# A change to a kernel

A Trainium2 kernel in raw Bass. Each change is traced through the code before it is run; then its result is given, and at the end why.

## The inputs

From the reference program:

~~~python
D_MODEL = 1024
BATCH = 1
SEQ = 256
DEPTH = 2
N_EVEN = (DEPTH + 1) // 2
N_ODD = DEPTH // 2
EPS = 1e-6
LRU_WIDTH = D_MODEL // 2
LRU_BLOCKS = 8
LRU_BLOCK = LRU_WIDTH // LRU_BLOCKS
CONV_W = 4
LRU_C = 8.0
FOX_HEADS = 8
FOX_HEAD_DIM = (D_MODEL // 2) // FOX_HEADS
FOX_WIDTH = FOX_HEADS * FOX_HEAD_DIM
Q_BLOCK = 128
EVEN_SPLITS = [LRU_WIDTH, 2 * LRU_WIDTH, 2 * LRU_WIDTH + FOX_WIDTH, 2 * LRU_WIDTH + 2 * FOX_WIDTH, 2 * LRU_WIDTH + 3 * FOX_WIDTH]
EVEN_IN = 2 * LRU_WIDTH + 3 * FOX_WIDTH + FOX_HEADS
GLA_HEADS = 4
GLA_DK = (D_MODEL // 2) // GLA_HEADS
GLA_DV = D_MODEL // GLA_HEADS
GLA_RANK = 16
GLA_TAU = 16.0
GLA_CHUNK = 64
GLA_KW = GLA_HEADS * GLA_DK
GLA_VW = GLA_HEADS * GLA_DV
ODD_SPLITS = [GLA_KW, 2 * GLA_KW, 2 * GLA_KW + GLA_VW, 2 * GLA_KW + 2 * GLA_VW]
ODD_IN = 2 * GLA_KW + 2 * GLA_VW + GLA_RANK
D_FF = 2816
N_EXPERTS = 8
TOP_K = 2
D_FF_EXPERT = 3584
N_MIXERS = 4
GROUP_W = D_MODEL // N_MIXERS
HEAD_DIM = 64
FFN_RESID = 0.5
SC_WIDTH = 3
def setup_inputs(seed=0):
    out = dict(first_inputs(seed))
    for name, value in second_inputs(seed + 1).items():
        if name != "x":
            out[name + "_2"] = value
    return out
def setup_inputs(seed=0):
    import zlib
    import numpy as np
    out = dict(_drawn_inputs(seed))
    spreads = {}
    factors = {'ev_ga_b': 8.0,
     'ev_gx_b': 8.0,
     'ev_f_b': 84.68,
     'od_gate_b': 8.159,
     'rk_k_a_2': 32.498,
     'od_head_norm': 2.757}
    for name, (base, spread) in spreads.items():
        noise = np.random.default_rng([zlib.crc32(name.encode()), seed]).standard_normal(out[name].shape)
        drawn = base * np.exp(spread * noise) if base else spread * noise
        out[name] = __import__('jax').numpy.asarray(drawn.astype(out[name].dtype))
    for name, factor in factors.items():
        out[name] = (out[name] * factor).astype(out[name].dtype)
    return out
~~~

## The kernel

This version passes the check below. Parts that the changes do not touch are left out, as marked.

~~~python
import math
from contextlib import ExitStack
import concourse.bass as bass
from concourse import mybir
F32 = mybir.dt.float32
F32R = mybir.dt.float32r
ALU = mybir.AluOpType
ACT = mybir.ActivationFunctionType
AX = mybir.AxisListType
P = 128
S = 256
TT = S // P
D = 1024
KT = D // P
# ... lines 15 to 46 left out
def build(nc, A, out):
    ctx = ExitStack()
    with ctx:
        ctx.enter_context(nc.allow_non_contiguous_dma(reason="small parameter rows"))
# ... lines 51 to 102 left out
        XHI, XLO = X2[:, :, 0, :], X2[:, :, 1, :]
# ... lines 104 to 119 left out
        ROWS = sb("rows", [P, 3, P])
# ... lines 121 to 144 left out
        BANKS = ctx.enter_context(nc.psum_tensor("bank", [P, 8, 512], F32))
        BANK = [BANKS[:, i, :] for i in range(8)]
# ... lines 147 to 152 left out
        hid_ready gate_lo gate_sum gate_ready up_lo rx_mm rx_made hid_made h_ready y_ready ssq_ready root_of_ssq y_ssq y_gained y_mean root_of_y diag_ready tp_ready xhi_ready x_ready ident_ready first_tp first_ready consts_ready cols_tp cols_ready
# ... lines 154 to 156 left out
        conv_ready gates_mm sig_ready aexp_ready lru_ready evhi_ready pn_ready root_in root_ready spx_ready spe_ready small_ready cum_ready cumev_ready
# ... lines 158 to 189 left out
            rows_of(f"mix_pre{l}", vec(A["mix_pre_g_2"][l]), 0)
            rows_of(f"ffn2_pre{l}", vec(A["ffn2_pre_g_2"][l]), 0)
        rows_of("head_norm", vec(A["od_head_norm"][0]), 0)
        rows_of("lam", vec(A["ev_lambda"][0]), 0)
        rows_of("conv_w", A["ev_conv_w"][0].rearrange("t (k p) -> (t k) p", p=P), 0)
        rows_of("conv_b", vec(A["ev_conv_b"][0]), 0)
        rows_of("ga_b", vec(A["ev_ga_b"][0]), 0)
        rows_of("gx_b", vec(A["ev_gx_b"][0]), 0)
        for l in range(2):
            for n, src in (("sc_conv_w", None), ("rk_mu", None), ("rk_w0", None), ("rk_a0", None), ("rk_k_k", None),
                           ("rk_k_a", None), ("rk_r_k", None), ("rk_ln_w", None), ("rk_ln_b", None),
                           ("cm_conv_w", None), ("cm_conv_b", None), ("cm_ln_w", None), ("cm_ln_b", None)):
                a = A[n + "_2"][l]
                if n in ("sc_conv_w", "cm_conv_w"):
                    a = a.rearrange("t (k p) -> (t k) p", p=P)
                elif n == "rk_r_k":
                    a = a.rearrange("(k x) d -> k (x d)", x=2)
                else:
                    a = vec(a)
                rows_of(f"{n}{l}", a, 1 + l)
        rows_of("gate_b", vec(A["od_gate_b"][0]), 1)
        FIRST_ROWS, FIRST_COLS = SIL[0:KT, 0, 0:P], SIL[:, 1, 0:KT]
        def col(name, i=0):
            if name == "norm_mix0":
                return FIRST_COLS[:, i:i + 1]
            tile, r = row_at[name]
            return COLS[:, tile, r + i:r + i + 1]
        def colr(name, n):
            tile, r = row_at[name]
            return COLS[:, tile, r:r + n]
        c = Carve()
        GA, GX = c(4, P), c(4, P)
        FB = c(8)
        EV_KEEP = c.at
        XR = c(4, S + 4)
        YR, Q, KZ = c(4, S), c(4, S), c(8, S)
        V = c(2, 512)
        XC, RG, IG, AE, TH = c(4, S), c(4, S), c(4, S), c(4, S), c(4, S)
        FLT = c(S, parts=8)
        SPX, SPE, SPN, SPR, SPS, SPP, SP = (c(20) for _ in range(7))
        c.at += -(ARENA_AT // 4 + c.at) % 128
        CTQ, CTK = (nc.alloc_sbuf_tensor_at(name, [P, S], F32R, offset=ARENA_AT + 4 * (c.at + at))
                    for name, at in (("ctq", 0), ("ctk", S)))
        CTH = nc.alloc_sbuf_tensor_at("cth", [P, 8, S], F32R, offset=ARENA_AT + 4 * (ARENA_W - 2 * D))
        c.at += 2 * S
        EYER, MASKR = (nc.alloc_sbuf_tensor_at(name, [P, P], F32R, offset=ARENA_AT + 4 * (c.at + at))
                       for name, at in (("eyer", 0), ("maskr", P)))
        c.at += 2 * P
        LFP = c(TT, P)
        HEAD = c(8)
# ... lines 240 to 246 stand in the diff
        RTP = [nc.alloc_sbuf_tensor_at(f"rt{part}", [P, KT, NE], F32R, offset=ARENA_AT + 4 * (c.at + i * KT * NE))
               for i, part in enumerate(("hi", "lo"))]
        c.at += 2 * KT * NE
        LOGT = c(S, parts=NE)
        c.at += (XHI_AT - ARENA_AT - 4 * c.at) % 512 // 4
        MOE_OVER = c.at
        OQ, OK, OV, OG = c(4, S), c(4, S), c(2, D), c(2, D)
        LRT = c(S, parts=16)
        GXX, GE, BC_, EB, ENB = c(4, S), c(4, S), c(4, S), c(4, S), c(4, S)
        KSR = c(2, 512)
        SCT = c(2, 512)
        ST = c(4, 256)
        MOE_END = c.at
        GATES = c(TT, NE)
        LOGITS, TOP, EQ1, EQ2 = c(TT, NE), c(TT, NE), c(TT, NE), c(TT, NE)
        GSM = c(TT, 8)
        SDEC = c(4, 4)
        ON = ARENA[:, MOE_OVER:MOE_OVER + 2 * D].rearrange("p (t d) -> p t d", t=TT)
        MSK, POS = c(TT, NE), c(TT, NE)
        FLAG = c(8)
        FLAG_I = FLAG[0:1, 0:1].bitcast(mybir.dt.int32)
        over = [MOE_OVER]
        def rounded(name, *dims):
            n = math.prod(dims)
            t_ = nc.alloc_sbuf_tensor_at(name, [P, *dims], F32R, offset=ARENA_AT + 4 * over[0])
            over[0] += n
            assert over[0] <= MOE_END
            return t_
        XG = [[rounded(f"xg{b}{part}", KT, 2 * P) for part in ("hi", "lo")] for b in range(2)]
        PSEL = rounded("psel", TT, NE, P)
        PSELT = rounded("pselt", NE, S)
        YEH, YEL = rounded("yeh", D), rounded("yel", D)
        HNH, HNL = ([part[:, 4 * t:4 * t + 4, :] for t in range(TT)] for part in (XHI, XLO))
        SILG, HIDG, HIDGHI, HIDGLO = (x[:, :, :].rearrange("p a b -> p (a b)") for x in (SIL, HID, HIDHI, HIDLO))
        c.at = over[0] = MOE_OVER
        DSIL, DHID = c(TT, GW), c(TT, GW)
        over[0] = c.at
        DHIDHI, DHIDLO = rounded("dhidhi", TT, GW), rounded("dhidlo", TT, GW)
        N_GROUPS = NE * GROUPS
        def m_chunk(G, i):
            return MOE["c0"] + (i if G == 0 else 12 * G - 4 + i)
        c = Carve(ARENA_W)
        UPW = c(256)
        SGW = c(4, P)
        SGB = c(P, parts=4)
        SGG, SGBB = c(256), c(256)
        ID2 = c(64)
        GB, GC, XA = c(2, S), c(2, S), c(2, S + 4)
        UU, VR = c(2, S), c(2, S)
        Z1, Z2 = c(2, S), c(2, S + 32)
# ... lines 297 to 347 left out
        def _(sp):
# ... lines 349 to 356 left out
            def rows(w, at_):
# ... lines 358 to 361 left out
            for ph in plan:
# ... lines 363 to 367 left out
                elif ph["kind"] == "out":
                    for i, kt in enumerate(ph.get("order", range(KT))):
                        load(c0 + i, (c0 + i) % RING, rows(ph["w"], kt * P))
                elif ph["kind"] == "moe":
                    for G in range(N_GROUPS + 1):
# ... lines 373 to 379 left out
                        if G > 0:
                            e, g = divmod(G - 1, GROUPS)
                            for j in range(4):
                                c_ = m_chunk(G, (8 if G < N_GROUPS else 0) + j)
                                load(c_, c_ % RING, rows(ph["w2"][e], g * GW + j * P))
                else:
# ... lines 386 to 394 left out
                    load(c0 + 4, (c0 + 4) % RING, rows(w2, 0))
                    with sp.Fori(1, F // 2) as i:
                        b = c0 + 6 * i - 1
                        w13(0, 2 * i, b, c0 + 5)
                        load(b + 2, (c0 + 7) % RING, rows(w2, (2 * i - 1) * P))
                        w13(0, 2 * i + 1, b + 3, c0 + 8)
                        load(b + 5, (c0 + 10) % RING, rows(w2, (2 * i) * P))
                    load(c0 + 3 * F - 1, (c0 + 3 * F - 1) % RING, rows(w2, (F - 1) * P))
# ... lines 403 to 411 left out
        def _(pool):
# ... lines 413 to 455 left out
            for c in range(2):
                b = slice(64 * c, 64 * c + 64)
                link(nc.gpsimd.tensor_copy(MASKS[b, 6, :], IDENT[b, b]))
                link(nc.gpsimd.tensor_tensor(MASKS[b, 7, :], UPPER[b, b], IDENT[b, b], ALU.subtract))
# ... lines 460 to 509 left out
        def _(pe):
# ... lines 511 to 516 left out
            def x_wait(first, kt):
                if first:
                    pe.wait_ge(s["x_ready"], nxt("x_ready"))
            def unit(ph, u, lo=0, hi=KT, banks=None, bank_unused=False):
                row, n, pieces = ph["units"][u]
                q = ph["q0"] + u
                if lo == 0 and not bank_unused:
                    wait(pe, "bank_free", q if banks else q - 1)
                for i, _, k0, kn in pieces:
                    c_ = ph["c0"] + i
                    wh, wl = (w[:, c_ % RING, 0:kn * n].rearrange("p (k n) -> p k n", k=kn) for w in (WHI, WLO))
                    for kt in range(max(k0, lo), min(k0 + kn, hi)):
# ... lines 529 to 532 left out
                        for t in range(TT if row else 1):
                            for a, (w, x) in enumerate(((wh, XHI), (wh, XLO), (wl, XHI))):
# ... lines 535 to 543 left out
            def up(c_, slot, q, qb, first, n):
                wait(pe, "bank_free", q - 1)
                for half in range(2):
# ... lines 547 to 554 left out
                    def by_low(start, stop):
                        for kt in range(KT):
                            mm_ = mm(bank[:, 0:S], wl[:, kt, :], XHI[:, kt, :], start=(start and kt == 0),
                                     stop=(stop and kt == KT - 1), skip_group_check=True)
                        return mm_
                    if first and half == 0:
                        for kt in range(KT):
                            pe.wait_ge(s["xhi_ready"], nxt("xhi_ready"))
                            mm(bank[:, 0:S], wl[:, kt, :], XHI[:, kt, :], start=(kt == 0), stop=False,
                               skip_group_check=True)
                            pe.wait_ge(s["x_ready"], nxt("x_ready"))
# ... lines 566 to 612 left out
            def moe_dense():
                def up(c_, slot, prior):
                    if not (isinstance(prior, int) and prior == 0):
                        pe.wait_ge(s["m_hidlo"], 2 * prior)
                    for i in range(8):
                        pe.wait_ge(s["lo_ready"], c_ + i + 1)
                        wh, wl = halves(slot + i)
                        for kk in range(2):
                            kt = 2 * (i % 4) + kk
                            for t in range(TT):
                                ts = slice(t * P, (t + 1) * P)
                                for a, (x, w) in enumerate(((XHI, wh), (XHI, wl), (XLO, wh))):
# ... lines 625 to 664 left out
            def moe_sparse():
# ... lines 666 to 675 left out
                def combine(bank, e, t, h):
                    hs = slice(h * 512, (h + 1) * 512)
# ... lines 678 to 700 left out
                def up_half(G, half):
                    e = G // GROUPS
                    xh, xl = XG[(e // 2) % 2]
                    slots = slice((e % 2) * P, (e % 2 + 1) * P)
# ... lines 705 to 828 left out
            def even_mixer(pr, ou):
                q0 = pr["q0"]
                def u(k, lo=0, hi=KT):
                    unit(pr, k, lo, hi)
# ... lines 833 to 846 left out
                pe.wait_ge(s["small_ready"], 1)
                mm(BANK[2][:, 0:P], LFP[:, 0, :], UPPER[:, :], start=True, stop=True)
                mm(BANK[2][:, P:S], LFP[:, 0, :], ONES[:, :], start=True, stop=False)
                mm(BANK[2][:, P:S], LFP[:, 1, :], UPPER[:, :], start=False, stop=True).then_inc(s["cum_ready"], 1)
                for k in range(6, 10):
                    u(k)
                pe.wait_ge(s["cols_ready"], 1)
                pe.wait_ge(s["conv_ready"], 1)
                for w, b in ((GA, 4), (GX, 6)):
                    for i in range(4):
                        last = mm(BANK[b + i // 2][:, (i % 2) * S:(i % 2 + 1) * S], w[:, i, :], XC[:, i, :],
                                  start=True, stop=True)
                    last.then_inc(s["gates_mm"], 1)
                for k in range(10, 13):
                    u(k)
                pe.wait_ge(s["loads_done"], 16 * N_LOADS)
                pe.wait_ge(s["consts_ready"], 2)
                pe.wait_ge(s["sig_ready"], 8)
                turn_columns(1, 3)
                x_at = nxt("x_ready", KT) - KT
                def out_part(kt, t):
                    c_ = ou["c0"] + kt
                    if t == 0:
                        wait(pe, "lo_ready", c_ + 1)
                        pe.wait_ge(s["x_ready"], x_at + kt + 1)
                    wh, wl = WHI[:, c_ % RING, :], WLO[:, c_ % RING, :]
                    for a, (x, w) in enumerate(((XHI, wh), (XHI, wl), (XLO, wh))):
                        for h in range(2):
                            last = mm(YB[t][h][:, :], x[:, kt, t * P:(t + 1) * P], w[:, h * 512:(h + 1) * 512],
                                      start=(kt == 0 and a == 0), stop=(kt == KT - 1 and a == 2))
                    if t == TT - 1:
                        last.then_inc(s["chunk_used"], 1)
                    elif kt == KT - 1:
                        last.then_inc(s["y_ready"], 1)
                def scores(v):
                    h, t = v // 2, v % 2
                    n = (t + 1) * P
                    wait(pe, "prob_ready", v - 1)
                    wait(pe, "bank_free", pr["q0"] + 12 + 2 * (h // 2))
                    mm(BANK[2 + t][:, 0:n], CTH[:, h, t * P:(t + 1) * P], CTK[:, 0:n], start=True, stop=False,
                       skip_group_check=True)
                    mm(BANK[2 + t][:, t * P:n], EYER[:, :], MASKR[:, :], start=False, stop=False, skip_group_check=True)
                    mm(BANK[2 + t][:, 0:n], Q[:, h // 2, t * P:(t + 1) * P], KZ[:, h, 0:n],
                       start=False, stop=True, skip_group_check=True).then_inc(s["score_ready"], 1)
                def turn_probs(v):
                    t = v % 2
                    pe.wait_ge(s["pn_ready"], v + 1)
                    wait(pe, "probt_copied", v - 1 if v <= 8 else v)
                    bank = BANK[4 + t] if v < 8 else BANK[1]
                    for b in range(t + 1):
                        last = tr(bank[:, b * P:(b + 1) * P], PR[:, t, b * P:(b + 1) * P], IDENT[:, :])
# ... lines 898 to 909 stand in the diff
                scores(0)
                scores(1)
                u(13)
                for v in range(16):
                    if v == 0:
                        u(14)
                        pe.wait_ge(s["cols_ready"], 2)
                    elif v < 7:
                        u(15 + (v - 1) // 2, (v - 1) % 2 * KT // 2, ((v - 1) % 2 + 1) * KT // 2)
                    elif v > 7:
                        if v == 8:
                            pe.wait_ge(s["probt_copied"], 8)
                        if v == 12:
                            pe.wait_ge(s["x_ready"], x_at + 6)
                        out_part((v - 8) % 4, (v - 8) // 4)
                    if v + 2 < 16:
                        scores(v + 2)
                    turn_probs(v)
                    if v:
                        values(v - 1)
                out_part(4, 0)
                values(15)
                out_part(4, 1)
                for kt in range(5, KT):
                    for t in range(TT):
                        out_part(kt, t)
            def odd_mixer(pr, ou):
                q0 = pr["q0"]
                def u(k, lo=0, hi=KT, banks=None):
                    unit(pr, k, lo, hi, banks)
                u(0)
                u(1)
                pe.wait_ge(s["bank_free"], q0 + 1)
                pe.wait_ge(s["router_ready"], 32)
                for i in range(4):
                    last = mm(BANK[6 + i // 2][:, (i % 2) * S:(i % 2 + 1) * S], GW2[:, i * P:(i + 1) * P], LRT[:, :],
                              start=True, stop=True)
                last.then_inc(s["gate_mm"], 1)
                for k in range(2, 9):
                    u(k)
                unit(pr, 9, bank_unused=True)
                pe.wait_ge(s["kdec_ready"], 1)
                for t in range(TT):
                    for h in range(4):
                        last = tr(BANK[6 + t][:, h * P:(h + 1) * P], GXX[:, h, t * P:(t + 1) * P], IDENT[:, :])
                last.then_inc(s["kstp_ready"], 1)
                pe.wait_ge(s["bank_free"], q0 + 9)
                for t in range(TT):
                    for h in range(4):
                        last = mm(BANK[t][:, h * P:(h + 1) * P], ENB[:, h, t * P:(t + 1) * P],
                                  EB[:, h, t * P:(t + 1) * P], start=True, stop=True)
# ... lines 961 to 1011 left out
                x_at = nxt("x_ready", KT) - KT
                for kt in range(KT):
# ... lines 1014 to 1019 left out
                    pe.wait_ge(s["x_ready"], x_at + kt + 1)
                    wh, wl = WHI[:, c_ % RING, :], WLO[:, c_ % RING, :]
                    for t in range(TT):
                        for a, (x, w) in enumerate(((XHI, wh), (XHI, wl), (XLO, wh))):
# ... lines 1024 to 1029 left out
            def router():
                for kt in range(KT):
                    pe.wait_ge(s["x_ready"], nxt("x_ready"))
                    for a, (w, x) in enumerate(((0, XHI), (1, XHI), (0, XLO))):
# ... lines 1034 to 1047 left out
            def hybrid(l, pr, ou):
                R = range
                q0 = pr["q0"]
                def u(k, lo=0, hi=KT):
                    unit(pr, k, lo, hi)
                def heads(h):
                    return 64 * (h % 2), h // 2, slice(h * P, (h + 1) * P), slice(h * 64, (h + 1) * 64)
# ... lines 1055 to 1092 left out
                def block(c):
                    return slice(64 * c, 64 * c + 64)
                def pairs(lh, rh, n, whole):
                    for par in R(2):
# ... lines 1097 to 1099 left out
                        for t in R(TT):
                            for hp in R(2):
# ... lines 1102 to 1105 left out
                                else:
                                    for c in R(2):
                                        ts = slice(t * P + 64 * c, t * P + 64 * c + 64)
# ... lines 1109 to 1214 left out
                def chunk(n):
                    return n // 2, slice(64 * (n % 2), 64 * (n % 2) + 64)
# ... lines 1217 to 1265 left out
                for n in R(1, 4):
                    for h in R(4):
                        o, i, _, _ = heads(h)
                        ts = slice(n * 64, (n + 1) * 64)
# ... lines 1270 to 1278 left out
                for pos, kt in enumerate(MIX_ORDER):
# ... lines 1280 to 1300 left out
                    for t in R(TT):
                        for a, (x, w) in enumerate(((XHI, wh), (XHI, wl), (XLO, wh))):
# ... lines 1303 to 1339 left out
        def _(act):
# ... lines 1341 to 1344 left out
            def split_hi(c_, slot, n=1024):
# ... lines 1346 to 1348 left out
                nc.scalar.copy(WHI[:, slot, 0:n], RAW[:, slot, 0:n]).then_inc(s["hi_ready"], 1)
# ... lines 1350 to 1371 left out
            def gain(name):
                for b in range(4):
                    act.wait_ge(s["tp_ready"], nxt("tp_ready"))
                    for j in range(2):
                        kt = 2 * b + j
                        af(XHI[:, kt, :], BANK[4 + b][:, j * S:(j + 1) * S], ACT.Copy, scale=col(name, kt))\
                            .then_inc(s["xhi_ready"], 1)
            def ffn(ph, m=0, T=None, n=S):
# ... lines 1380 to 1391 left out
                def gate_lo(t_, m_):
                    b = (qs + t_) % 2
                    act.wait_ge(s["chunk_used"], cs + (3 * t_ if t_ else 1) + 6 * m_)
                    nc.scalar.copy(GATE_LO[:, b, :], BANK[2 * b][:, S:2 * S]).then_inc(s["gate_lo"], 1)
                def up_lo(t_, m_):
                    b = (qs + t_) % 2
                    act.wait_ge(s["chunk_used"], cs + (3 * t_ + 1 if t_ else 2) + 6 * m_)
                    nc.scalar.copy(UP_LO[:, b, :], BANK[2 * b + 1][:, S:2 * S]).then_inc(s["up_lo"], 1)
# ... lines 1400 to 1425 left out
            def moe_dense():
# ... lines 1427 to 1432 left out
                def turned(n):
                    for t in range(TT):
                        act.wait_ge(s["d_tp"], 2 * n + t + 1)
                        nc.scalar.copy(DHIDHI[:, t, :], BANK[t][:, :]).then_inc(s["m_hidhi"], 1)
                act.wait_ge(s["hnl_ready"], TT)
                for b in range(4):
                    act.wait_ge(s["m_tp"], b + 1)
                    for j in range(2):
                        kt = 2 * b + j
                        af(XHI[:, kt, :], BANK[4 + b][:, j * S:(j + 1) * S], ACT.Copy, scale=col("norm_ffn1", kt))\
# ... lines 1443 to 1465 left out
            def moe_sparse():
                naux = [0]
                def aux(G, half):
                    e, g = divmod(G, GROUPS)
                    u = 2 * (g - 1) + half
                    if g in (1, 2):
                        naux[0] += 1
                        if e == 0:
                            act.wait_ge(s["aux_mm"], naux[0])
                            nc.scalar.copy(PSELT[:, 2 * u:2 * u + 2, :],
                                           BANK[7][:, :].rearrange("p (e n) -> p e n", e=2)).then_inc(s["aux_free"], 1)
                    elif g >= 3 and e % 2 == 1 and e < NE - 1:
                        naux[0] += 1
                        if u < 8:
                            act.wait_ge(s["aux_mm"], naux[0])
                            nc.scalar.copy(XG[((e + 1) // 2) % 2][0][:, 2 * (u - 4):2 * (u - 4) + 2, :],
                                           BANK[7][:, :].rearrange("p (k n) -> p k n", k=2))\
                                .then_inc(s["aux_free"], 1)
                def hidden_hi(G):
                    act.wait_ge(s["m_tp"], G + 1)
                    nc.scalar.copy(HIDGHI, BANK[6][:, :]).then_inc(s["m_hidhi"], 1)
# ... lines 1487 to 1497 left out
                def expert_out(e, used):
                    act.wait_ge(s["chunk_used"], used)
                    for h in range(2):
                        nc.scalar.copy(YEH[:, h * 512:(h + 1) * 512], BANK[4 + h][:, :]).then_inc(s["yeh_ready"], 1)
                top[0] = MOE["c0"] + LEAD
                for u in range(4):
                    act.wait_ge(s["rows_done"], u + 1)
                    nc.scalar.copy(XG[0][0][:, 2 * u:2 * u + 2, :],
# ... lines 1506 to 1517 left out
                nc.scalar.copy(YEH[:, 0:512], BANK[4][:, :]).then_inc(s["yeh_ready"], 1)
                act.wait_ge(s["chunk_used"], m_chunk(N_GROUPS, 3) + 1)
                nc.scalar.copy(YEH[:, 512:1024], BANK[5][:, :]).then_inc(s["yeh_ready"], 1)
                load_root()
                ahead(m_chunk(N_GROUPS, 3), LEAD, end)
            def post(ph):
                for t in range(TT):
# ... lines 1525 to 1528 left out
                    for h in range(2):
                        if h:
                            act.wait_ge(s["y_gained"], nxt("y_gained", 2) - 1)
                        af(XLO[:, 4 * t + 2 * h:4 * t + 2 * h + 2, :], YB[t][h][:, :].rearrange("p (a b) -> p a b", a=2),
                           ACT.Square, scale=ROOT_D[t] if ph["kind"] == "ffn" else D ** -0.5,
                           accum_out=STAT[:, 4 + 2 * h + t:5 + 2 * h + t]).then_inc(s["y_ssq"], 1)
                        if t == TT - 1:
                            act.wait_ge(s["y_mean"], nxt("y_mean"))
                            af(STAT[:, 18 + h:19 + h], STAT[:, 8 + h:9 + h], ACT.Sqrt).then_inc(s["root_of_y"], 1)
            def even_mixer(pr, ou):
                c0, q0, oc = pr["c0"], pr["q0"], ou["c0"]
                def evict(u, dst, func, scale=1.0):
                    act.wait_ge(s["chunk_used"], c0 + u + 4)
                    act.wait_ge(s["bank_free"], q0 + u)
                    af(dst, BANK[(q0 + u) % 2][:, 0:S], func, scale=scale).then_inc(s["bank_free"], 1)
                def evict_keys(u):
                    act.wait_ge(s["chunk_used"], c0 + u + 4)
                    act.wait_ge(s["bank_free"], q0 + u)
                    for x in range(2):
                        last = af(KZ[64 * x:64 * x + 64, u - 11 + x, :], BANK[(q0 + u) % 2][64 * x:64 * x + 64, 0:S], ACT.Copy)
                    last.then_inc(s["bank_free"], 1)
                for i in range(5):
                    ahead(c0 + i)
                act.wait_ge(s["chunk_used"], c0 + 5)
                act.wait_ge(s["bank_free"], q0 + 1)
                for t in range(TT):
                    last = nc.scalar.copy(V[:, t, :], row_bank(q0 + 1, 512, t))
                last.then_inc(s["bank_free"], 1)
                ahead(c0 + 5)
                ahead(c0 + 6)
                act.wait_ge(s["spx_ready"], 1)
                af(SPE[:, :], SPN[:, :], ACT.Exp).then_inc(s["spe_ready"], 1)
                ahead(c0 + 7)
                ahead(c0 + 8)
                for i in range(4):
                    ahead(c0 + 9 + i)
                    evict(6 + i, YR[:, i, :], ACT.Gelu_apprx_tanh)
                for n, (g, name, b) in enumerate(((RG, "ga_b", 4), (IG, "gx_b", 6))):
                    act.wait_ge(s["gates_mm"], n + 1)
                    for i in range(4):
                        af(g[:, i, :], BANK[b + i // 2][:, (i % 2) * S:(i % 2 + 1) * S], ACT.Sigmoid,
                           bias=col(name, i)).then_inc(s["sig_ready"], 1)
                ahead(c0 + 13)
                evict(10, Q[:, 0, :], ACT.Copy, 64 ** -0.5)
                act.wait_ge(s["sig_ready"], 8)
                for i in range(4):
                    af(AE[:, i, :], RG[:, i, :], ACT.Exp, scale=SPR[:, i:i + 1]).then_inc(s["aexp_ready"], 1)
                ahead(c0 + 14)
                evict_keys(11)
                for i in range(4):
                    af(TH[:, i, :], RG[:, i, :], ACT.Tanh, scale=SPS[:, i:i + 1]).then_inc(s["aexp_ready"], 1)
                load_root()
                evict(12, Q[:, 1, :], ACT.Copy, 64 ** -0.5)
                ahead(c0 + 15)
                act.wait_ge(s["root_in"], 1)
                af(TH[:, :, :], TH[:, :, :], ACT.Sqrt).then_inc(s["root_ready"], 1)
                def hi(kt, src):
# ... lines 1586 to 1595 stand in the diff
                    wait(act, "pv_ready", v - 1)
                    bank = BANK[4 + t] if v < 8 else BANK[1]
                    nc.scalar.copy(PT[:, t, 0:t + 1, :], bank[:, 0:(t + 1) * P].rearrange("p (b q) -> p b q", b=t + 1))\
                        .then_inc(s["probt_copied"], 1)
                def exps(v):
                    t, n = v % 2, (v % 2 + 1) * P
                    act.wait_ge(s["logit_ready"], v + 1)
                    wait(act, "probt_ready", v - 1)
                    af(PR[:, t, 0:n], BANK[2 + t][:, 0:n], ACT.Exp, bias=AMX[:, v:v + 1],
                       accum_out=ASUM[:, v:v + 1]).then_inc(s["prob_ready"], 1)
                exps(0)
                exps(1)
                evict_keys(13)
                ahead(c0 + 16)
                for v in range(16):
                    if v == 0:
                        evict(14, Q[:, 2, :], ACT.Copy, 64 ** -0.5)
                    if v == 2:
                        evict_keys(15)
                    if v == 4:
                        evict(16, Q[:, 3, :], ACT.Copy, 64 ** -0.5)
                    if v == 6:
                        evict_keys(17)
                    copy(v)
                    if v + 2 < 16:
                        exps(v + 2)
                    if v in (0, 3, 5, 6):
                        ahead(c0 + {0: 17, 3: 18, 5: 19, 6: 20}[v])
                    if v == 6:
                        act.wait_ge(s["lru_ready"], 1)
                        for kt in range(2):
                            hi(kt, YR[:, kt, :])
                    if v == 7:
                        for kt in (2, 3):
                            hi(kt, YR[:, kt, :])
                    if v in (8, 9):
                        hi_heads(v - 8)
                    if v == 12:
                        hi_heads(2)
                    if v in (8, 10, 11):
                        ahead(oc + {8: 0, 10: 1, 11: 2}[v])
                    if v > 12:
                        ahead(oc + v - 10)
                ahead(oc + 6)
                hi_heads(3)
                ahead(oc + 7)
                load_root()
            def odd_mixer(pr, ou):
                c0, q0, oc = pr["c0"], pr["q0"], ou["c0"]
                def evict(u, dst):
                    act.wait_ge(s["chunk_used"], c0 + u + 1)
                    act.wait_ge(s["bank_free"], q0 + u)
                    nc.scalar.copy(dst, BANK[(q0 + u) % 2][:, 0:S]).then_inc(s["bank_free"], 1)
# ... lines 1649 to 1682 left out
                for t in range(TT):
                    last = nc.scalar.copy(KSR[:, t, :], BANK[6 + t][:, :])
# ... lines 1685 to 1714 left out
            def gain_part(name, b):
                act.wait_ge(s["tp_ready"], nxt("tp_ready"))
                for j in range(2):
                    kt = 2 * b + j
                    af(XHI[:, kt, :], BANK[b][:, j * S:(j + 1) * S], ACT.Copy, scale=col(name, kt))\
                        .then_inc(s["xhi_ready"], 1)
            def router():
                act.wait_ge(s["score_ready"], 17)
                for t in range(TT):
                    act.wait_ge(s["hng_ready"], t + 1)
                    nc.scalar.copy(HNH[t], quarters(HN[:, t, :])).then_inc(s["hnh_ready"], 1)
                act.wait_ge(s["spx_ready"], 2)
                af(GSM[:, :, 2], GSM[:, :, 1], ACT.Exp).then_inc(s["spe_ready"], 1)
            def hybrid(l, pr, ou):
# ... lines 1729 to 1756 left out
                nc.scalar.copy(GG.rearrange("p a b -> p (a b)"), BANK[4][:, :]).then_inc(s["up_ready"], 1)
# ... lines 1758 to 1770 left out
                nc.scalar.copy(RB.rearrange("p a b -> p (a b)"), BANK[2][:, :]).then_inc(s["row_out"], 1)
                act.wait_ge(s["mix_tp"], 7 * l + 3)
                nc.scalar.copy(RHSA[:, :, :, 64:P], BANK[3][:, :].rearrange("p (t h j) -> p t h j", t=TT, h=4))\
                    .then_inc(s["row_out"], 1)
                act.wait_ge(s["mix_tp"], 7 * l + 4)
                nc.scalar.copy(RK.rearrange("p a b -> p (a b)"), BANK[5][:, :]).then_inc(s["row_out"], 1)
                evict(7, Z2[:, 0, 32:S + 32], ACT.Sigmoid)
                ahead(c0 + 8)
                for t in R(TT):
                    act.wait_ge(s["mix_tp"], 7 * l + t + 5)
                    nc.scalar.copy(XX[:, t, :], BANK[2 + t][:, 0:256]).then_inc(s["x0_ready"], 1)
                ahead(c0 + 9)
                evict(8, Z2[:, 1, 32:S + 32], ACT.Sigmoid)
                for lv in R(1, 6):
                    if lv > 1:
                        for t in R(TT):
                            act.wait_ge(s["t1_mm"], 10 * l + 2 * (lv - 1) + t + 1)
                            nc.scalar.copy(T1[t][:, :], BANK[2 + t][:, 0:256]).then_inc(s["t1_ready"], 1)
                    ahead(c0 + 9 + lv)
                    for t in R(TT):
                        act.wait_ge(s["xx_mm"], 10 * l + 2 * (lv - 1) + t + 1)
                        if lv < 5:
                            nc.scalar.copy(XX[:, t, :], BANK[4 + 2 * t][:, 0:256]).then_inc(s["inv_ready"], 1)
                        nc.scalar.copy(XT[:, t, :], BANK[5 + 2 * t][:, 0:256]).then_inc(s["inv_ready"], 1)
                    if lv == 3:
                        act.wait_ge(s["chunk_used"], last_of(11) + 1)
                        act.wait_ge(s["bank_free"], q0 + 11)
                        nc.scalar.copy(VR[:, :, :], BANK[(q0 + 11) % 2][:, :].rearrange("p (t d) -> p t d", t=TT))\
# ... lines 1799 to 1806 left out
                nc.scalar.copy(RHSA[:, :, :, 0:64], BANK[5][:, :].rearrange("p (t h j) -> p t h j", t=TT, h=4))\
# ... lines 1808 to 1810 left out
                nc.scalar.copy(UW[:, 0, :, :], BANK[2][:, :].rearrange("p (h j) -> p h j", h=4)).then_inc(s["uw0_ready"], 1)
# ... lines 1812 to 1814 left out
                def hi(kt, n, src):
                    nc.scalar.copy(XHI[:, kt:kt + n, :], src).then_inc(s["mixhi_ready"], 1)
                act.wait_ge(s["chunk_used"], last_of(19) + 1)
                act.wait_ge(s["uu_ready"], l + 1)
                hi(2, 2, UU[:, :, :])
                act.wait_ge(s["bank_free"], q0 + 20)
                hi(0, 2, GB[:, :, :])
# ... lines 1822 to 1831 left out
                hi(6, 2, Z1[:, :, :])
                ahead(oc + 2)
                ahead(oc + 3)
                for i in R(2):
                    act.wait_ge(s["yc_ready"], 2 * l + i + 1)
                    hi(4 + i, 1, YO[:, i:i + 1, :])
# ... lines 1838 to 1877 left out
        def _(dve):
# ... lines 1879 to 1886 left out
            def split_lo(slot, n=1024):
                V_.tensor_tensor(WLO[:, slot, 0:n], RAW[:, slot, 0:n], WHI[:, slot, 0:n].bitcast(F32), ALU.subtract)\
# ... lines 1889 to 1894 left out
            def split_x(src, a, b, inc=0):
                link(V_.tensor_copy(XHI[:, a:b, :], src))
                ins = V_.tensor_tensor(XLO[:, a:b, :], src, XHI[:, a:b, :].bitcast(F32), ALU.subtract)
                if inc:
                    ins.then_inc(s["x_ready"], inc)
# ... lines 1900 to 1941 left out
            def gain(name):
                for b in range(4):
                    dve.wait_ge(s["xhi_ready"], nxt("xhi_ready", 2))
                    for j in range(2):
                        kt = 2 * b + j
                        V_.scalar_tensor_tensor(XLO[:, kt, :], BANK[4 + b][:, j * S:(j + 1) * S], col(name, kt),
                                                XHI[:, kt, :].bitcast(F32), ALU.mult, ALU.subtract)\
                            .then_inc(s["x_ready"], 1)
            def ffn(ph, m=0, T=None, n=S):
# ... lines 1951 to 1964 left out
                def hidden(j, m_):
# ... lines 1966 to 1976 left out
                    V_.tensor_tensor(HIDLO[:, b, 0:n], HID[:, b, 0:n], HIDHI[:, b, 0:n].bitcast(F32), ALU.subtract)\
# ... lines 1978 to 2006 left out
            def moe_dense():
# ... lines 2008 to 2012 left out
                def turned(n):
                    for t in range(TT):
                        dve.wait_ge(s["m_hidhi"], 2 * n + t + 1)
                        V_.tensor_tensor(DHIDLO[:, t, :], BANK[t][:, :], DHIDHI[:, t, :].bitcast(F32), ALU.subtract)\
                            .then_inc(s["m_hidlo"], 1)
                for kt in range(KT):
                    dve.wait_ge(s["xgh_ready"], 2 * (kt // 2) + 2)
                    V_.scalar_tensor_tensor(XLO[:, kt, :], BANK[4 + kt // 2][:, (kt % 2) * S:(kt % 2 + 1) * S],
                                            col("norm_ffn1", kt), XHI[:, kt, :].bitcast(F32), ALU.mult, ALU.subtract)\
# ... lines 2022 to 2044 left out
            def moe_sparse():
# ... lines 2046 to 2050 left out
                def add_expert(bank, e, t, h):
                    hs = slice(h * 512, (h + 1) * 512)
# ... lines 2053 to 2069 left out
                def hidden_lo(G):
                    dve.wait_ge(s["m_hidhi"], G + 1)
                    V_.tensor_tensor(HIDGLO, BANK[6][:, :], HIDGHI.bitcast(F32), ALU.subtract)\
# ... lines 2073 to 2084 left out
                def expert_out(e):
                    for h in range(2):
                        dve.wait_ge(s["yeh_ready"], 2 * e + h + 1)
                        V_.tensor_tensor(YEL[:, h * 512:(h + 1) * 512], BANK[4 + h][:, :],
                                         YEH[:, h * 512:(h + 1) * 512].bitcast(F32), ALU.subtract)\
# ... lines 2090 to 2128 left out
            def post(ph, resid):
# ... lines 2130 to 2134 left out
                for t in range(TT):
                    y_wait(ph, t)
                    for h in (1, 0):
                        if h == 0:
                            dve.wait_ge(s["y_ssq"], nxt("y_ssq"))
                        hs = slice(h * 512, (h + 1) * 512)
# ... lines 2141 to 2167 left out
            def even_mixer(pr, ou):
# ... lines 2169 to 2207 left out
                for half in range(2):
                    cols = slice(half * P, (half + 1) * P)
# ... lines 2210 to 2219 left out
                        w = col("conv_w", 4 * j + i)
                        if j == 0:
                            last = V_.tensor_scalar(XC[:, i, :], x, w, col("conv_b", i), ALU.mult, ALU.add)
                        else:
                            last = V_.scalar_tensor_tensor(XC[:, i, :], x, w, XC[:, i, :], ALU.mult, ALU.add)
                    if j < 3:
                        link(last)
                last.then_inc(s["conv_ready"], 1)
                dve.wait_ge(s["conv_ready"], 1)
                dve.wait_ge(s["cum_ready"], 1)
                V_.tensor_scalar(CTK[0:64, :], BANK[2][0:64, 0:S], -1.0, None, ALU.mult)
                link(V_.tensor_copy(CTQ[64:128, :], BANK[2][64:128, 0:S]))
                V_.scalar_tensor_tensor(CTK[32:40, :], BANK[2][32:40, 0:S], -1.0, CTK[32:40, :].bitcast(F32),
                                        ALU.mult, ALU.subtract)
                V_.tensor_tensor(CTQ[96:104, :], BANK[2][96:104, 0:S], CTQ[96:104, :].bitcast(F32), ALU.subtract)\
                    .then_inc(s["cumev_ready"], 1)
                dve.wait_ge(s["cumev_ready"], 1)
                squares = flat_(XR)[:, 0:4 * S]
                for j in range(3):
                    ahead(c0 + 10 + j)
                for h in range(8):
                    last = V_.tensor_scalar(CTH[:, h, :], CTQ[:, :].bitcast(F32), HEAD[:, h:h + 1], None, ALU.mult)
                last.then_inc(s["cumev_ready"], 1)
                dve.wait_ge(s["sig_ready"], 8)
                link(V_.tensor_tensor(flat_(IG), flat_(IG), flat_(XC), ALU.mult))
                ahead(c0 + 13)
                dve.wait_ge(s["aexp_ready"], 4)
                link(V_.tensor_tensor(squares, flat_(AE), flat_(AE), ALU.mult))
                ahead(c0 + 14)
                dve.wait_ge(s["cols_tp"], 2)
                for t in (1, 2):
                    last = V_.tensor_copy(COLS[:, t, :], BANK[6 - t][:, 0:P])
                last.then_inc(s["cols_ready"], 1)
                dve.wait_ge(s["cols_ready"], 2)
                dve.wait_ge(s["aexp_ready"], 8)
                V_.scalar_tensor_tensor(flat_(TH), squares, 1.0, flat_(TH), ALU.add, ALU.mult)\
                    .then_inc(s["root_in"], 1)
                def row_max(v):
                    t, n = v % 2, (v % 2 + 1) * P
                    dve.wait_ge(s["score_ready"], v + 1)
                    V_.tensor_reduce(AMX[:, v:v + 1], BANK[2 + t][:, 0:n], AX.X, ALU.max, negate=True)\
                        .then_inc(s["logit_ready"], 1)
                def normalized(v):
                    t, n = v % 2, (v % 2 + 1) * P
                    dve.wait_ge(s["prob_ready"], v + 1)
                    link(V_.reciprocal(AREC[:, v:v + 1], ASUM[:, v:v + 1]))
                    V_.tensor_scalar(PR[:, t, 0:n], PR[:, t, 0:n], AREC[:, v:v + 1], None, ALU.mult)\
                        .then_inc(s["pn_ready"], 1)
                def lo(kt, src):
                    dve.wait_ge(s["evhi_ready"], kt + 1)
# ... lines 2270 to 2281 stand in the diff
                normalized(0)
                for v in range(16):
                    if v + 1 < 16:
                        normalized(v + 1)
                    if v + 2 < 16:
                        row_max(v + 2)
                    if v == 0:
                        dve.wait_ge(s["root_ready"], 1)
                        link(V_.tensor_tensor(flat_(IG), flat_(IG), flat_(TH), ALU.mult))
                    if v in (1, 3, 6, 7, 8):
                        ahead(c0 + {1: 16, 3: 17, 6: 18, 7: 19, 8: 20}[v])
                    if v in (2, 4):
                        for i in (v - 2, v - 1):
                            last = V_.tensor_tensor_scan(XC[:, i, :], AE[:, i, :], IG[:, i, :], 0.0, ALU.mult, ALU.add)
                        link(last)
                    if v == 5:
                        dve.wait_ge(s["bank_free"], q0 + 10)
                        V_.tensor_tensor(flat_(YR), flat_(YR), flat_(XC), ALU.mult).then_inc(s["lru_ready"], 1)
                        dve.wait_ge(s["lru_ready"], 1)
                    if v == 7:
                        lo(0, YR[:, 0, :])
                        lo(1, YR[:, 1, :])
                    if v == 8:
                        lo(2, YR[:, 2, :])
                        lo(3, YR[:, 3, :])
                    if v in (9, 10):
                        lo_heads(v - 9)
                    if v == 12:
                        lo_heads(2)
                    if v in (10, 11, 12):
                        ahead(oc + v - 10)
                    if v > 12:
                        ahead(oc + v - 10)
                ahead(oc + 6)
                lo_heads(3)
                ahead(oc + 7)
                dve.wait_ge(s["x_ready"], 16)
                mark("mixer_done")
            def odd_mixer(pr, ou):
                c0, q0, oc = pr["c0"], pr["q0"], ou["c0"]
                ahead(c0)
                dve.wait_ge(s["chunk_used"], c0 + 1)
                V_.tensor_copy(LRT[:, :], BANK[q0 % 2][0:16, 0:S]).then_inc(s["bank_free"], 1)
                ahead(c0 + 1)
                dve.wait_ge(s["router_ready"], 32)
                link(V_.tensor_copy(RTP[0][:, :, :], RT))
                link(V_.tensor_tensor(RTP[1][:, :, :], RT, RTP[0][:, :, :].bitcast(F32), ALU.subtract))
                ahead(c0 + 2)
                dve.wait_ge(s["gate_mm"], 1)
                for i in range(4):
# ... lines 2332 to 2341 left out
                link(V_.scalar_tensor_tensor(flat_(GE), flat_(GXX), 0.0, flat_(GE), ALU.min, ALU.subtract))
                link(V_.tensor_tensor_scan(flat_(BC_), RESET[:, :], flat_(GE), 0.0, ALU.mult, ALU.add))
                b16 = flat_(BC_).rearrange("p (c j) -> p c j", j=64)
                V_.tensor_tensor(flat_(GXX).rearrange("p (c j) -> p c j", j=64),
                                 b16[:, :, 63:64].broadcast_to([P, 16, 64]), b16, ALU.subtract)\
# ... lines 2347 to 2383 left out
                for t in range(TT):
# ... lines 2385 to 2388 left out
                    for h in range(2):
                        hs = slice(h * 256, (h + 1) * 256)
# ... lines 2391 to 2412 left out
            def gain_part(name, b):
                dve.wait_ge(s["xhi_ready"], nxt("xhi_ready", 2))
                for j in range(2):
                    kt = 2 * b + j
                    V_.scalar_tensor_tensor(XLO[:, kt, :], BANK[b][:, j * S:(j + 1) * S], col(name, kt),
                                            XHI[:, kt, :].bitcast(F32), ALU.mult, ALU.subtract)\
                        .then_inc(s["x_ready"], 1)
            def router():
# ... lines 2421 to 2429 left out
                def lo_rows(t):
                    dve.wait_ge(s["hnh_ready"], t + 1)
                    V_.tensor_tensor(HNL[t], quarters(HN[:, t, :]), HNH[t].bitcast(F32), ALU.subtract)\
# ... lines 2433 to 2441 left out
                V_.tensor_tensor(GSM[:, :, 1], GSM[:, :, 3], GSM[:, :, 0], ALU.subtract).then_inc(s["spx_ready"], 1)
# ... lines 2443 to 2476 left out
            def hybrid(l, pr, ou):
# ... lines 2478 to 2489 left out
                def shifted(dst, src, i, n):
                    link(V_.tensor_tensor(dst, src[:, :, 3:S + 3], src[:, :, 4:S + 4], ALU.subtract))
# ... lines 2492 to 2509 left out
                V_.tensor_tensor(flat_(PPV), flat_(CB), flat_(SGW_), ALU.subtract).then_inc(s["pc_ready"], 1)
# ... lines 2511 to 2515 left out
                for i in R(2):
                    last = V_.tensor_scalar(KP[:, i, :], AV[:, i, :], 1.0, col(f"rk_k_a{l}", i), ALU.subtract, ALU.mult)
# ... lines 2518 to 2587 left out
                def rows_norm(k):
# ... lines 2589 to 2598 left out
                    elif k == 1:
                        for t in R(TT):
                            last = V_.tensor_scalar(VR[:, t, :], VR[:, t, :], VAG[:, 2 * t:2 * t + 1], NT[:, t:t + 1],
                                                    ALU.subtract, ALU.mult)
# ... lines 2603 to 2630 left out
                rows = BANK[4][:, :].rearrange("p (h i) -> p h i", h=8)
                link(V_.tensor_reduce(NX, rows, AX.X, ALU.add))
                link(V_.tensor_scalar(NT, NX, -1.0 / 64, None, ALU.mult))
                V_.tensor_tensor(heads8(RV), rows, NT.rearrange("p (h i) -> p h i", i=1).broadcast_to([P, 8, 64]), ALU.add)\
# ... lines 2635 to 2705 left out
                def lo(kt, n, src, k):
                    dve.wait_ge(s["mixhi_ready"], 5 * l + k)
                    V_.tensor_tensor(XLO[:, kt:kt + n, :], src, XHI[:, kt:kt + n, :].bitcast(F32), ALU.subtract)\
                        .then_inc(s["mix_ready"], 1)
                lo(2, 2, UU[:, :, :], 1)
                lo(0, 2, GB[:, :, :], 2)
# ... lines 2712 to 2727 left out
                lo(6, 2, Z1[:, :, :], 3)
# ... lines 2729 to 2733 left out
                for i in R(2):
                    dve.wait_ge(s["yc_ready"], 2 * l + i + 1)
                    lo(4 + i, 1, YO[:, i:i + 1, :], 4 + i)
# ... lines 2737 to 2817 left out
~~~

## The check

Each version is built for the chip and then run in the instruction-level simulator with its race detector on. The run must end, and the outputs must be finite and agree with the reference within bounds. A version can fail by a data race, a semaphore race, a deadlock, NaN or inf, wrong values, a read of memory that it has not written, or a refusal by the build. The simulator fills memory that was never written with NaN and refuses most reads of bytes that still belong to an earlier tile.

## Change 1, to the kernel above

~~~diff
--- before.py
+++ after.py
@@ -240,7 +240,7 @@
         PR = c(2, S)
         PT = c(2, 2, P)
         AMX, ASUM, AREC = c(16), c(16), c(16)
-        PVB = (BANK[6], BANK[7], BANK[0], BANK[0])
+        PVB = (BANK[6][:, 0:S], BANK[7][:, 0:S], BANK[0][:, 0:S], BANK[0][:, S:2 * S])
         c = Carve()
         GW2 = c(512, parts=16)
         RT = c(KT, NE)
@@ -898,12 +898,10 @@
                     last.then_inc(s["probt_ready"], 1)
                 def values(v):
                     h, t = v // 2, v % 2
-                    o = S * (h % 2) + t * P
+                    o = 64 * (h % 2)
                     pe.wait_ge(s["probt_copied"], v + 1)
-                    if v == 12:
-                        pe.wait_ge(s["x_ready"], x_at + 7)
                     for b in range(t + 1):
-                        last = mm(PVB[h // 2][:, o:o + P], V[:, b, h // 2 * P:(h // 2 + 1) * P],
+                        last = mm(PVB[h // 2][o:o + 64, t * P:(t + 1) * P], V[:, b, h * 64:(h + 1) * 64],
                                   PT[:, t, b, :], start=(b == 0), stop=(b == t))
                     last.then_inc(s["pv_ready"], 1)
                 pe.wait_ge(s["cumev_ready"], 2)
@@ -1586,10 +1584,7 @@
                     nc.scalar.copy(XHI[:, kt, :], src).then_inc(s["evhi_ready"], 1)
                 def hi_heads(p):
                     act.wait_ge(s["pv_ready"], 4 * p + 4)
-                    for x in range(2):
-                        rows = slice(64 * x, 64 * x + 64)
-                        last = nc.scalar.copy(XHI[rows, 4 + p, :], PVB[p][rows, x * S:(x + 1) * S])
-                    last.then_inc(s["evhi_ready"], 1)
+                    hi(4 + p, PVB[p])
                 def copy(v):
                     t = v % 2
                     act.wait_ge(s["probt_ready"], v + 1)
@@ -2270,12 +2265,7 @@
                     V_.tensor_tensor(XLO[:, kt, :], src, XHI[:, kt, :].bitcast(F32), ALU.subtract)\
                         .then_inc(s["x_ready"], 1)
                 def lo_heads(p):
-                    dve.wait_ge(s["evhi_ready"], 4 + p + 1)
-                    for x in range(2):
-                        rows = slice(64 * x, 64 * x + 64)
-                        last = V_.tensor_tensor(XLO[rows, 4 + p, :], PVB[p][rows, x * S:(x + 1) * S],
-                                                XHI[rows, 4 + p, :].bitcast(F32), ALU.subtract)
-                    last.then_inc(s["x_ready"], 1)
+                    lo(4 + p, PVB[p])
                 row_max(0)
                 row_max(1)
                 ahead(c0 + 15)
~~~

### Trace

1. Hunks in order.
   - Hunk 1: `PVB` changes from whole banks 6, 7, 0, 0 to 256-column views: bank 6 cols 0:256, bank 7 cols 0:256, bank 0 cols 0:256, bank 0 cols 256:512.
   - Hunk 2: `values(v)` writes 64 output partitions at `o = 64 * (h % 2)`, with 64 columns of `V`. The PE wait at v == 12 on `x_ready` for `x_at + 7` goes.
   - Hunk 3: `hi_heads` makes one ACT copy through `hi(4 + p, PVB[p])`, raising `evhi_ready` by one.
   - Hunk 4: `lo_heads` becomes `lo(4 + p, PVB[p])` on DVE, waiting on `evhi_ready` and raising `x_ready`.

2. Values and shapes. `V = c(2, 512)` holds eight heads of 64.
   - v=0: h=0, t=0, output bank 6 rows 0:64, cols 0:128, stationary `V[:, 0, 0:64]`, moving `PT[:, 0, 0, :]`, one matmul.
   - v=7: h=3, t=1, output bank 7 rows 64:128, cols 128:256, `V[:, b, 192:256]`, b = 0, 1.
   - v=15: h=7, t=1, output bank 0 rows 64:128, cols 384:512, `V[:, b, 448:512]`.
   - Each matmul contracts 128 key rows and gives 64 × 128. The old form computed both heads of the pair and read only the matching 64 rows, so the values agree.

3. Is an output at partition 64 legal? The Trainium skill (TensorE) puts column tiles at start partitions 0/32/64/96, with the output's start partition choosing the tile. Starts 0 and 64 fit, and the 64 rows stay within 128. The output view is 128 fp32 columns in one bank. This closes.

4. Do accumulation flags of one head harm another? For t=1, b=0 has start and b=1 has stop, issued back to back in one `values` call, so no other matmul to that bank lies between. A start at v=13 clears bits of bank 0 over quadrants 0 and 1, but not data. Pair 2's finished sums in cols 0:256 survive. The group itself is sound.

5. Are all bytes of a pair written before the full-width read? Pair p covers v = 4p to 4p+3: rows 0:64 for both column halves, then rows 64:128 for both. `hi_heads` waits `act.wait_ge(s["pv_ready"], 4 * p + 4)`: 4, 8, 12, 16. `last.then_inc(s["pv_ready"], 1)` gives one count per v. All [128, 256] entries are written under each view. This closes.

6. `hi` and `lo` counts. `hi(kt, src)` is `nc.scalar.copy(XHI[:, kt, :], src).then_inc(s["evhi_ready"], 1)`, and it stands before `hi_heads`. `lo` waits `evhi_ready` at kt + 1, which for kt = 4 + p is 5, 6, 7, 8, the same thresholds as the removed line. `x_ready` still rises once per tile. One PSUM input and one SBUF input on DVE respects the one-PSUM-input limit. No count is lost, so no new hang arises here.

7. The removed wait. Formerly pairs 2 and 3 shared bank 0 and the same columns, and `pe.wait_ge(s["x_ready"], x_at + 7)` held v=12 until `lo_heads(2)` had finished. With cols 0:256 and 256:512 the bytes are disjoint. Does anything else still order pair 3's writes after pair 2's reads, which lie in the same bank and the same partitions?

8. PE near the place, by loop trip.
   - v=12: wait `x_at + 6` (four YR tiles and head pairs 0 and 1), `out_part(0, 1)`, `scores(14)`, `turn_probs(12)`, `values(11)`, which brings `pv_ready` to 12.
   - v=13: `out_part(1, 1)`, which has no x wait because `if t == 0` guards it; `scores(15)`; `turn_probs(13)`; `values(12)`.
   - `scores(15)` needs `prob_ready` 15 − 1 and an old `bank_free` count. `exps(13)` raises `prob_ready` to 14, and ACT runs it in its trip 11.
   - `turn_probs(13)` needs `pn_ready` 14, from `normalized(13)`, and `probt_copied` 13 at most.
   - `values(12)` needs `probt_copied` 13, from `copy(12)`.

9. ACT in its trip 12: `copy(12)`, `exps(14)`, then `hi_heads(2)`. The count `probt_copied` = 13 comes from `copy(12)`, which is ahead of `hi_heads(2)` in the queue. Waiting on it says nothing of the later copy. `exps(14)` would raise `prob_ready` to 15, still before `hi_heads(2)`, and PE does not ask for it before `values(12)`.

10. DVE in its trip 12: `normalized(13)`, `row_max(14)`, then `lo_heads(2)`. `pn_ready` = 14 comes from the first of these, so it does not imply the third. `lo_heads(2)` raises `x_ready` to `x_at + 7`, and PE's last demand before `values(12)` is `x_at + 6`. `out_part(4, 0)`, a later wait on that semaphore, stands after the loop.

11. So the write `PVB[3][0:64, 0:128]`, which is bank 0 partitions 0:64 cols 256:384, has no order against two reads of bank 0 cols 0:256 over all 128 partitions: the ACT copy in `hi_heads(2)` and the DVE subtract in `lo_heads(2)`. Quadrants 0 and 1 are common. The Trainium skill (PSUM) says a TensorE write and a ScalarE or VectorE read on one bank × quadrant collide even at disjoint columns, that the hardware does not stall, and that readers mostly get wrong data. Its rule is to guard by bank × quadrant, not by address.

12. Could timing save it? After `values(11)`, PE runs the matmuls of `out_part(1, 1)`, `scores(15)` and the turns of v=13 before `values(12)`, while the ACT copy and DVE subtract are short. The reads may well finish first in one run. That is duration only, not a wait, and a DVE or ACT delay breaks it. The passing code orders such accesses by bank: in `post`, DVE takes half 1 first and waits `y_ssq`, while ACT waits `y_gained`.

13. Does the same overlap occur elsewhere in bank 0? At v=8, `values(8)` writes bank 0 after `probt_copied` 9. ACT's unit evictions at trips 4 and 6 precede `copy(8)` in its FIFO. Pairs 0 and 1 have their own banks, and the `x_at + 6` wait precedes the t=1 half of `out_part`. After pair 3, `hi_heads(3)` waits `pv_ready` 16. Only pair 2 against pair 3 is exposed.

14. Weighing. Arithmetic, shapes and semaphore totals hold. The one fault is the dropped `x_at + 7` wait: the bytes no longer overlap, but bank 0 and two quadrants do, with nothing ordering `values(12)` after `hi_heads(2)` and `lo_heads(2)`. The missing order holds on every schedule; actual overlap is only possible. The forecast is a PSUM bank conflict reported as a data race; the doubt is whether disjoint columns are reported when the timing does not overlap.

Verdict before the run: it fails with a data race (chance of passing: 29 in 100).

### Result

The version failed with a data race.

~~~text
PsumBankConflict: PSUM bank conflict (core 0): Activation READ(bank) and the earlier PE WRITE(bank) both use PSUM bank 0, partitions 0-31, and nothing orders them: the earlier instruction is PE instruction #624 and engine Activation is only synchronized with PE instructions through #612.
Prior Instruction I-3011 :  PE Matmult wait:S[probt_copied]>=13 out=[dt.float32@bank_set+256:[[4096, 64], [1, 128]]] in=[dt.float32@arena_set+14352:[[19696, 128], [1, 128]], dt.float32@arena_set+6552:[[19696, 128], [1, 64]]] start_tensor_calc=True stop_tensor_calc=True tile_size=(128, 64) tile_position=(0, 0)  update:S[pv_ready]++1
Current Instruction I-16123 : ACT TensorCopy wait:S[pv_ready]>=12 out=[dt.float32r@x2_set+3072:[[4096, 128], [1, 256]]] in=[dt.float32@bank_set:[[4096, 128], [1, 256]]]  update:S[evhi_ready]++1
~~~

## Trying a fix

Step 11 found it: I-3011 is `values(12)`, writing 64 partitions from column 256; I-16123 is `hi_heads(2)`, reading columns 0:256 of bank 0. Its `pv_ready` 12 covers PE only through #612, not #624. The removed `x_at + 7` wait must return.

~~~diff
--- before.py
+++ after.py
@@ -901,4 +901,6 @@
                     o = 64 * (h % 2)
                     pe.wait_ge(s["probt_copied"], v + 1)
+                    if v == 12:
+                        pe.wait_ge(s["x_ready"], x_at + 7)
                     for b in range(t + 1):
                         last = mm(PVB[h // 2][o:o + 64, t * P:(t + 1) * P], V[:, b, h * 64:(h + 1) * 64],
~~~

The seventh `x_ready` comes from `lo_heads(2)`, itself after `hi_heads(2)` through `evhi_ready` 7, so both reads of bank 0 precede `values(12)`. No cycle appears: those reads need `values(11)`, and the DVE trip needs `scores(14)`, both issued earlier on PE. The passing kernel held the same wait. The half-width matmuls, full-width copies and column views stay; the remaining risk is a second fault hidden behind this one. Chance of passing: 92 in 100.

The patched version passed the check.

The run confirms that the restored wait orders `values(12)` after both readers of bank 0; the patched version was not run on a chip. The patch cures the fault with no more order than needed. It gives up the change's removal of that wait, and so any overlap of `values(12)` with `hi_heads(2)` and `lo_heads(2)`; the 64-row matmuls, column views and full-width copies stay.

## Why change 1 failed

By the Trainium skill's PSUM page, order between two engines' accesses is owed by bank × quadrant, not by address. On a chip, an actual overlap of a TensorE write and such a read raises `PSUM_COLLISION` and mostly spoils the read, even at disjoint columns. Before the change, the wait for `x_at + 7` protected these lines: `lo_heads(2)` supplies that count only after `hi_heads(2)`.

The trace in hindsight. The forecast was right. Steps 7 to 11 decided it, and they hold: neither `copy(12)` nor the wait for `x_at + 6` orders the write after the two readers.

The first result settles the doubt in step 14: disjoint columns are reported when order is missing. The message names the ACT read; the DVE read in `lo_heads(2)` is the same hazard, not run to a report of its own. Step 8's `bank_free` remark rests on eviction counts partly left out, and step 13's remark on `out_part` rests on `YB`, whose banks are left out; neither bears on the finding.

To carry over. When an edit moves two PSUM results to separate columns of one bank and drops the wait between them, check that any two accesses of that bank by different engines among PE, ACT and DVE, reads and writes alike, are still ordered where they share a quadrant.
